# A change to a kernel

A Trainium2 kernel in raw Bass. Each change is traced through the code before it is run; then its result is given, and at the end why.

## The inputs

From the reference program:

~~~python
D_MODEL = 1024
BATCH = 1
SEQ = 512
DEPTH = 1
HGRN_HEADS = 4
HGRN_HEAD_DIM = 128
HGRN_WIDTH = HGRN_HEADS * HGRN_HEAD_DIM
HGRN_CHUNK = 64
FOX_HEADS = 8
FOX_HEAD_DIM = 64
FOX_WIDTH = FOX_HEADS * FOX_HEAD_DIM
FOX_QBLOCK = 128
PEER_HEADS = 8
PEER_DK = 256
PEER_DK_HALF = PEER_DK // 2
N_KEYS = 128
N_EXPERTS = N_KEYS * N_KEYS
PEER_TOPK = 16
PEER_CHUNK = 128
RMS_EPS = 1e-6
_IN_SIZES = (HGRN_WIDTH, HGRN_WIDTH, HGRN_WIDTH, HGRN_WIDTH,
             FOX_WIDTH, FOX_WIDTH, FOX_WIDTH, FOX_HEADS,
             D_MODEL, D_MODEL)
IN_WIDTH = sum(_IN_SIZES)
IN_SPLITS = tuple(int(v) for v in np.cumsum(_IN_SIZES)[:-1])
kernel_name = "hgrn2_fox_gated_peer_block"
_drawn_inputs = setup_inputs
def setup_inputs(seed: int = 0) -> dict:
    key = jax.random.key(seed)
    ks = jax.random.split(key, 16)
    f32 = jnp.float32
    nrm = lambda k, shape, s: jax.random.normal(k, shape, f32) * s
    return {
        "x": nrm(ks[0], (BATCH, SEQ, D_MODEL), 1.0),
        "norm_mix_w": 1.0 + nrm(ks[1], (DEPTH, D_MODEL), 0.02),
        "w_in": nrm(ks[2], (DEPTH, D_MODEL, IN_WIDTH), D_MODEL ** -0.5),
        "hgrn_lb_logits": nrm(ks[3], (DEPTH + 1, HGRN_WIDTH), 0.5),
        "hgrn_norm_w": 1.0 + nrm(ks[4], (DEPTH, HGRN_WIDTH), 0.02),
        "fox_f_bias": 2.0 + nrm(ks[5], (DEPTH, FOX_HEADS), 0.5),
        "w_branch_hgrn": nrm(ks[6], (DEPTH, HGRN_WIDTH, D_MODEL), HGRN_WIDTH ** -0.5),
        "w_branch_fox": nrm(ks[7], (DEPTH, FOX_WIDTH, D_MODEL), FOX_WIDTH ** -0.5),
        "w_out": nrm(ks[8], (DEPTH, D_MODEL, D_MODEL), D_MODEL ** -0.5),
        "norm_ffn_w": 1.0 + nrm(ks[9], (DEPTH, D_MODEL), 0.02),
        "peer_w_q": nrm(ks[10], (DEPTH, D_MODEL, PEER_HEADS * PEER_DK), D_MODEL ** -0.5),
        "peer_sub_keys": nrm(ks[11], (DEPTH, PEER_HEADS, 2, N_KEYS, PEER_DK_HALF), PEER_DK_HALF ** -0.5),
        "peer_u": nrm(ks[12], (DEPTH, N_EXPERTS, D_MODEL), D_MODEL ** -0.5),
        "peer_v": nrm(ks[13], (DEPTH, N_EXPERTS, D_MODEL), 0.5),
        "norm_final_w": 1.0 + nrm(ks[14], (D_MODEL,), 0.02),
    }
def setup_inputs(seed=0):
    import zlib
    import numpy as np
    out = dict(_drawn_inputs(seed))
    spreads = {}
    factors = {'hgrn_norm_w': 3.012, 'norm_final_w': 2.874}
    for name, (base, spread) in spreads.items():
        noise = np.random.default_rng([zlib.crc32(name.encode()), seed]).standard_normal(out[name].shape)
        drawn = base * np.exp(spread * noise) if base else spread * noise
        out[name] = __import__('jax').numpy.asarray(drawn.astype(out[name].dtype))
    for name, factor in factors.items():
        out[name] = (out[name] * factor).astype(out[name].dtype)
    return out
~~~

## The kernel

This version passes the check below. Parts that the changes do not touch are left out, as marked.

~~~python
import concourse.bass as bass
from concourse import mybir
from contextlib import ExitStack
F32 = mybir.dt.float32
F32R = mybir.dt.float32r
BF16 = mybir.dt.bfloat16
U32 = mybir.dt.uint32
ALU = mybir.AluOpType
ACT = mybir.ActivationFunctionType
AX = mybir.AxisListType
P = 128
D = 1024
T = 512
KD = D // P
NT = T // P
HH, HF = 4, 8
DHF = 64
PH = 8
NK = 128
NC = NK
TOPK = 16
EPS = 1e-6
W = KD * P
LOWEST = -3.0e38
RAW, SPL, RING = 4, 8, 4
LEAD = 4
LOAD_LEAD = 7
# ... lines 28 to 42 left out
NQ = PH * 2
U0 = WQ0 + NQ
V0 = U0 + NC
N_UNITS = V0 + NC
# ... lines 47 to 53 left out
TB = 32
QUAD = 4
TS = 3
DT = T - P
S0 = TS * P
TILES = [3, 0, 1, 2]
SLOTS = PH * TOPK
# ... lines 61 to 66 stand in the diff
    lo = 2 * (n - HG_STEP0)
    return [e for e in (lo, lo + 1) if 0 <= e < EV * HH]
def exp_slot(e):
    return ((e // EV) * LEVELS + e % EV) % 3
def spl_slot(n):
    return n % SPL if n < U0 else n % RING
def spl_before(n):
    return max([m for m in range(max(0, n - SPL), n) if spl_slot(m) == spl_slot(n)], default=None)
def build(nc, xT, w_in, norm_mix, lb_logits, hgrn_norm, fox_bias, w_a, w_b, w_out, norm_ffn, w_q, keys,
# ... lines 76 to 81 left out
    def sb(ctx, name, shape, dt=F32):
        return ctx.enter_context(nc.sbuf_tensor(name, shape, dt))
    def sem(name):
        return outer.enter_context(nc.semaphore(name))
    with outer:
        raw = sb(outer, "raw", [P, RAW, W])
        spl_a = sb(outer, "spl_a", [P, 2, RING, W], F32R)
        act = sb(outer, "act", [P, 2, KD, T], F32R)
        ab = sb(outer, "ab", [P, KD, T])
        cst = sb(outer, "cst", [P, 3, P])
        nrm = sb(outer, "nrm", [P, 4, KD])
        ident, ones = cst[:, 0, :], cst[:, 2, :]
        bank = [outer.enter_context(nc.psum_tensor(f"bank{i}", [P, T], F32)) for i in range(6)]
# ... lines 95 to 102 left out
        hi_done, lo_done, unit_used = sem("hi_done"), sem("lo_done"), sem("unit_used")
# ... lines 104 to 117 left out
        def load_unit(sp, n):
            if n >= RAW:
                sp.wait_ge(lo_done, n - RAW + 1)
            s = n % RAW
            if BR0 <= n < WO0:
                c = (n - BR0) * P
                dst = raw[:, s, :].rearrange("p (k c) -> p k c", k=KD)
                sp.dma_start(dst[:, 0:4, :], w_a[:, c:c + P].rearrange("(k p) c -> p k c", p=P)) \
                    .then_inc(unit_loaded[s], 16)
                sp.dma_start(dst[:, 4:8, :], w_b[:, c:c + P].rearrange("(k p) c -> p k c", p=P)) \
                    .then_inc(unit_loaded[s], 16)
            elif n < U0:
                sp.dma_start(raw[:, s, :].rearrange("p (k c) -> p k c", k=KD), unit_source(n)) \
                    .then_inc(unit_loaded[s], 16)
            else:
                sp.dma_start(raw[:, s, :], unit_source(n)).then_inc(unit_loaded[s], 16)
# ... lines 134 to 137 left out
        def split_hi(eng, n):
            s = n % RAW
            eng.wait_ge(unit_loaded[s], 16 * loads_before(n, s))
            if spl_before(n) is not None:
                eng.wait_ge(unit_used, last_step(spl_before(n)) + 1)
            eng.activation(spl(n, 0, slice(0, W)), raw[:, s, :], ACT.Copy).then_inc(hi_done, 1)
        def split_lo(eng, n):
            eng.wait_ge(hi_done, n + 1)
            eng.tensor_tensor(spl(n, 1, slice(0, W)), raw[:, n % RAW, :],
                              spl(n, 0, slice(0, W)).bitcast(F32), ALU.subtract).then_inc(lo_done, 1)
# ... lines 148 to 151 left out
        def unit_product(out, n, src, chunks=None, cols=slice(0, T)):
            for k in range(KD):
                if chunks:
                    chunks[0].wait_ge(chunks[1], k + 1)
                c = slice(k * P, (k + 1) * P)
                ins = passes(out, spl(n, 0, c), spl(n, 1, c), src[:, 0, k, cols], src[:, 1, k, cols],
                             k == 0, k == KD - 1)
            return ins
        ctx = ExitStack()
        with ctx:
# ... lines 162 to 206 left out
            block = ctx.enter_context(nc.Block())
# ... lines 208 to 210 left out
            def _(sp):
# ... lines 212 to 234 left out
            def _(pool):
                pool.memset(ones_row[:, :], 1.0).then_inc(pool_zero, 1)
                pool.memset(s_diag[:, :, :], 0.0).then_inc(pool_zero, 1)
                pool.memset(head_row[:, :, :], 0.0).then_inc(pool_zero, 1)
                pool.memset(negc3[:, :], 0.0).then_inc(pool_zero, 1)
                pool.wait_ge(consts_in, 16)
                pool.tensor_copy(masked[:, :, :], cst[:, 0:2, :]).then_inc(pool_zero, 1)
                pool.wait_ge(mask_in, 16)
                pool.tensor_copy(masks[:, :, :].rearrange("p l t -> p (l t)"), probs[:, 0:8 * P]) \
                    .then_inc(pool_zero, 1)
                for n in range(LEAD):
                    split_lo(pool, n)
                for n in range(N_IN):
                    split_lo(pool, n + LEAD)
# ... lines 249 to 285 left out
            def _(act_e):
                act_e.wait_ge(pool_zero, 1)
                act_e.activation(stat[:, 0, :], ones_row[:, 0:4], ACT.Sqrt)
                for k in range(0, KD, 2):
                    act_e.wait_ge(x_in[k // 2], 16)
                    act_e.activation(kc[:, k, :], late[:, k, :], ACT.Square).then_inc(squares[0], 1)
                split_hi(act_e, 0)
                act_e.wait_ge(mean_ready, 1)
                act_e.activation(lev[:, 1, :], lev[:, 0, :], ACT.Sqrt).then_inc(root_ready, 1)
                for k in range(KD):
                    act_e.wait_ge(xn_ready, k + 1)
                    act_e.activation(act[:, 0, k, :], late[:, k, :], ACT.Copy).then_inc(xn_hi, 1)
# ... lines 298 to 301 left out
                for n in range(N_IN):
                    split_hi(act_e, n + LEAD)
                    pr = bank[n % 2]
                    act_e.wait_ge(unit_used, n + 1)
# ... lines 306 to 311 left out
                    elif n < FV0:
                        act_e.activation(hv[:, n - HI0, :], pr[:, :], ACT.Copy).then_inc(proj_out[n % 2], 1)
                    elif n < FF0:
                        act_e.activation(fv[:, n - FV0, :], pr[:, :], ACT.Copy).then_inc(proj_out[n % 2], 1)
# ... lines 316 to 320 left out
                    elif n < GA0:
                        act_e.activation(fk[:, n - FK0, :], pr[:, :], ACT.Copy).then_inc(proj_out[n % 2], 1)
                    elif n < HG0:
# ... lines 324 to 326 left out
                        act_e.activation(spill[:, g % 2, :], pr[:, :], ACT.Copy).then_inc(proj_out[n % 2], 1)
# ... lines 328 to 346 left out
                    if 0 <= h < 2 * HF:
                        if h % 2 == 0:
                            act_fox_exp(act_e, h // 2)
                        else:
                            for j in range(4):
# ... lines 352 to 354 left out
                                act_e.activation(probs_t[:, PT_OFF[j]:PT_OFF[j] + PT_LEN[j]],
                                                 fox_tr_bank(j), ACT.Copy).then_inc(fx_trout, 1)
                    if n == 34:
                        for h in range(HH):
                            act_e.wait_ge(hg_post, EV * (h + 1))
                            act_e.activation(kk[:, h, :], ab[:, h, :], ACT.Square).then_inc(on_sq, 1)
                    if n == 36:
                        for h in range(HH):
                            act_e.wait_ge(on_mean, h + 1)
                            act_e.activation(cum[:, h, :], cum[:, h, :], ACT.Sqrt).then_inc(on_root, 1)
            @block.vector
            def _(dve):
# ... lines 367 to 466 left out
                for n in range(N_IN):
# ... lines 468 to 528 left out
                    if n == 35:
                        for h in range(HH):
                            dve.wait_ge(on_mm, h + 1)
                            dve.tensor_scalar(cum[:, h, :], bank[2 + h % 2][:, :], 1.0 / P, EPS,
                                              ALU.mult, ALU.add).then_inc(on_mean, 1)
# ... lines 534 to 547 left out
            def _(pe):
# ... lines 549 to 553 left out
                def project(n):
                    pe.wait_ge(lo_done, last_step(n) + 1)
# ... lines 556 to 558 left out
                    if HI0 <= n < FF0:
                        i, s0 = n % 4, (n & ~3) % SPL
                        t = slice(i * P, (i + 1) * P)
                        half = spl_a if s0 < RING else spl_b
# ... lines 563 to 568 left out
                    ins.then_inc(unit_used, 1)
# ... lines 570 to 657 left out
        ctx = ExitStack()
        with ctx:
# ... lines 660 to 682 left out
            block = ctx.enter_context(nc.Block())
# ... lines 684 to 688 left out
            def _(sp):
# ... lines 690 to 715 left out
            def _(pool):
                for n in range(BR0, U0):
                    split_lo(pool, n + LEAD)
            @block.scalar
            def _(act_e):
                for k in range(KD):
                    act_e.activation(abs_[:, 0, k, :], ab[:, k, :], ACT.Copy).then_inc(ab_hi, 1)
                for n in range(BR0, U0):
                    split_hi(act_e, n + LEAD)
                    if n < WO0:
# ... lines 726 to 730 left out
                        act_e.activation(act[:, 0, c, :], mbuf[:, c % 2, :], ACT.Copy).then_inc(m_hi, 1)
                    elif n < WQ0:
# ... lines 733 to 736 left out
                        act_e.activation(sqb[:, c % 2, :], ab[:, c, :], ACT.Square).then_inc(h_sq, 1)
                        act_e.wait_ge(hw_ready, c + 1)
                        act_e.activation(abs_[:, 0, c, :], mbuf[:, c % 2, :], ACT.Copy).then_inc(hw_hi, 1)
                    else:
                        k = n - WQ0
                        if k == 0:
                            act_e.wait_ge(h_mean, 1)
                            act_e.activation(nb[:, 1, :], nb[:, 0, :], ACT.Sqrt).then_inc(h_root, 1)
                        if k < KD:
                            act_e.wait_ge(x2_ready, k + 1)
                            act_e.activation(act[:, 0, k, :], mbuf[:, k % 2, :], ACT.Copy).then_inc(x2_hi, 1)
            @block.vector
            def _(dve):
# ... lines 750 to 753 left out
                for c in range(KD):
                    dve.wait_ge(sg_ready, c + 1)
                    dve.wait_ge(unit_used, BR0 + c + 1)
# ... lines 757 to 766 left out
                for c in range(KD):
                    dve.wait_ge(xres_in[c % 2], 16 * (c // 2 + 1))
                    dve.wait_ge(unit_used, WO0 + c + 1)
# ... lines 770 to 780 left out
                dve.tensor_scalar(nb[:, 0, :], bank[6][:, :], 1.0 / D, EPS, ALU.mult, ALU.add).then_inc(h_mean, 1)
# ... lines 782 to 791 left out
                for j in range(NQ):
                    dve.wait_ge(unit_used, WQ0 + j + 1)
# ... lines 794 to 811 left out
            def _(pe):
                for c in range(KD):
                    n = BR0 + c
                    pe.wait_ge(lo_done, n + 1)
# ... lines 816 to 823 left out
                    ins.then_inc(unit_used, 1)
# ... lines 825 to 828 left out
                for c in range(KD):
                    n = WO0 + c
                    pe.wait_ge(lo_done, n + 1)
                    if c >= 2:
                        pe.wait_ge(h_ready, c - 1)
                    unit_product(bank[4 + c % 2][:, :], n, act, (pe, m_lo) if c == 0 else None) \
                        .then_inc(unit_used, 1)
# ... lines 836 to 848 left out
                def token_rows(k):
                    pe.wait_ge(x2_ready, k + 1)
                    nc.tensor.transpose(x_rows[:, k // 4, k % 4 * P:(k % 4 + 1) * P],
                                        mbuf[:, k % 2, S0:S0 + P], ident).then_inc(x2_tr, 1)
                for j in range(NQ):
                    n = WQ0 + j
                    pe.wait_ge(lo_done, n + 1)
                    if j >= 2:
                        pe.wait_ge(qt_ready, j - 1)
                    unit_product(bank[j % 2][:, :], n, abs_, (pe, hw_lo) if j == 0 else None).then_inc(unit_used, 1)
# ... lines 859 to 871 left out
        rows = sb(outer, "rows", [P, ROWS, D])
        expert = sb(outer, "expert", [P, SLOTS], U32)
        z_row = sb(outer, "z_row", [P, SLOTS])
        g_row = sb(outer, "g_row", [P, SLOTS])
        a_row = sb(outer, "a_row", [P, SLOTS])
        v_rows = v_tab.rearrange("a b d -> (a b) d")
        mix_in = [sem("mix_in0"), sem("mix_in1")]
        gelu_stored = [sem(f"gelu_stored{i}") for i in range(4)]
        expert_ready = sem("expert_ready")
# ... lines 881 to 891 stand in the diff
        def gather(pool, g):
            if g < SLOTS:
                pool.wait_ge(expert_ready, g // (2 * TOPK) + 1)
            if g >= ROWS:
                pool.wait_ge(row_used, g - ROWS + 1)
            s = g % SLOTS
            pool.indirect_dma_start(out=rows[:, g % ROWS, :], out_offset=None,
                                    in_=u_rows[:, :] if g < SLOTS else v_rows,
                                    in_offset=bass.IndirectOffsetOnAxis(ap=expert[:, s:s + 1], axis=0)) \
                .then_inc(row_in[g % ROWS], 16)
        def u_dot(dve, g, x):
            row = rows[:, g % ROWS, :]
            dve.wait_ge(row_in[g % ROWS], 16 * (g // ROWS + 1))
            dve.scalar_tensor_tensor(out=row, in0=row, scalar=1.0, in1=x, op0=ALU.mult, op1=ALU.mult,
                                     accum_out=z_row[:, g:g + 1]).then_inc(row_used, 1)
# ... lines 907 to 929 stand in the diff
            tchain = sem("tchain")
            hot_ready, hotg_ready = sem("hot_ready"), sem("hotg_ready")
            quad_done = sem("quad_done")
            quad_out = sem("quad_out")
            stage_stored = [sem("stage_stored0"), sem("stage_stored1")]
            def small(at):
                return bank[3][:, at:at + 4 * TOPK]
# ... lines 937 to 987 stand in the diff
                    split_lo(pool, U0 + LEAD + j)
# ... lines 989 to 996 stand in the diff
                    n = U0 + j
                    split_hi(act_e, n + LEAD)
                    for i in range(NT):
                        if EXP_AT[i] == j:
                            act_e.wait_ge(tk_shift, i + 1)
                            act_e.activation(slot[:, i % 2, 2, :, :], slot[:, i % 2, 2, :, :], ACT.Exp) \
                                .then_inc(tk_exp, 1)
                    act_e.wait_ge(unit_used, n + 1)
                    if j >= 4:
                        act_e.wait_ge(gelu_stored[j % 4], 16 * (j // 4))
                    act_e.activation(gl[:, j % 4, :], bank[j % 2][:, 0:DT], ACT.Gelu).then_inc(z_free, 1)
                    for q in range(NQUAD):
# ... lines 1009 to 1011 left out
                        act_e.wait_ge(quad_done, q + 1)
                        if at == 0 and b >= 2:
                            act_e.wait_ge(stage_stored[b % 2], 16 * (b // 2))
                        act_e.activation(stage[:, b % 2, :, at:at + QUAD],
                                         bank[4 + q % 2][:, :].rearrange("p (t c) -> p c t", t=QUAD),
                                         ACT.Copy).then_inc(quad_out, 1)
                        if at == TB - QUAD:
                            act_e.wait_ge(quad_out, q + 1)
                            act_e.dma_start(dense_d[b, :, :], stage[:, b % 2, :, :].rearrange("p c t -> p (c t)")) \
                                .then_inc(stage_stored[b % 2], 16)
                    for q in range(NQUAD):
                        if quad_chunk(q) == j + 1:
                            act_e.wait_ge(hot_ready, q + 1)
                            for t in range(QUAD):
                                col = q * QUAD + t
                                ins = act_e.activation(hot[:, q % HOTS, 1, t, :], hot[:, q % HOTS, 1, t, :],
                                                       ACT.Copy, scale=slot_t[:, 2, col:col + 1])
# ... lines 1029 to 1037 stand in the diff
                made = [0, 0]
                def mark(ins):
                    count[0] += 1
                    ins.then_inc(tchain, 1)
                def settle(hold=False):
                    dve.wait_ge(tchain, count[0])
                    if hold:
                        dve.nop(nofuse=True)
                def dots(n):
                    for g in range(made[0], made[0] + n):
                        u_dot(dve, g, x_rows[:, :, :].rearrange("p b t -> p (b t)"))
                    made[0] += n
                def quads(n):
                    for q in range(made[1], made[1] + n):
                        if q >= HOTS:
                            dve.wait_ge(quad_done, q - HOTS + 1)
                        cols = slice(q * QUAD, (q + 1) * QUAD)
                        dve.tensor_tensor(hot[:, q % HOTS, :, :, :],
                                          iota.unsqueeze(1).unsqueeze(1).to_broadcast([P, 2, QUAD, NK]),
                                          slot_t[:, 0:2, cols].unsqueeze(3).to_broadcast([P, 2, QUAD, NK]),
                                          ALU.is_equal).then_inc(hot_ready, 1)
                    made[1] += n
# ... lines 1060 to 1066 left out
                def top16(lists, n, m, x):
                    rest = [knock[:, l * n:(l + 1) * n] for l in range(len(lists))]
                    for values, index, src in lists:
                        ins = dve.max(values[:, 0:8], src)
                    mark(ins)
                    fill(m, x)
                    settle(hold=True)
                    for values, index, src in lists:
                        dve.max_index(index[:, 0:8], values[:, 0:8], src)
                    for (values, index, src), left in zip(lists, rest):
                        ins = dve.match_replace(left, values[:, 0:8], src, LOWEST)
                    mark(ins)
                    fill(m, x + 1)
                    settle(hold=True)
                    for (values, index, src), left in zip(lists, rest):
                        ins = dve.max(values[:, 8:16], left)
                    mark(ins)
                    fill(m, x + 2) if len(lists) == 4 else None
                    settle(hold=True)
                    for (values, index, src), left in zip(lists, rest):
                        ins = dve.max_index(index[:, 8:16], values[:, 8:16], left)
                    mark(ins)
                def retrieve_pair(i, p):
                    m = 4 * i + p
# ... lines 1091 to 1099 stand in the diff
                    mark(dve.tensor_tensor(cand[:, :, :, :],
                                           top_v[:, :, 0, :].unsqueeze(3).to_broadcast([P, 2, TOPK, TOPK]),
                                           top_v[:, :, 1, :].unsqueeze(2).to_broadcast([P, 2, TOPK, TOPK]),
                                           ALU.add))
                    fill(m, 3)
                    settle(hold=True)
                    top16([(pair_v[:, i % 2, h + a, :], pair_i[:, a, :],
                            cand[:, a, :, :].rearrange("p a b -> p (a b)")) for a in range(2)], TOPK * TOPK, m, 4)
# ... lines 1108 to 1128 left out
                def expert_rows(p):
                    h = slice(2 * p, 2 * p + 2)
                    mark(dve.scalar_tensor_tensor(out=expert_f[:, :, :], in0=slot[:, 0, 0, h, :],
                                                  scalar=float(NC), in1=slot[:, 0, 1, h, :],
                                                  op0=ALU.mult, op1=ALU.add))
                    settle()
                    dve.tensor_copy(expert[:, 2 * p * TOPK:(2 * p + 2) * TOPK],
                                    expert_f[:, :, :].rearrange("p h k -> p (h k)")).then_inc(expert_ready, 1)
                def shift(i):
                    dve.tensor_tensor(slot[:, i % 2, 2, :, :], pair_v[:, i % 2, :, :],
                                      pair_v[:, i % 2, :, 0:1].to_broadcast([P, PH, TOPK]), ALU.subtract) \
                        .then_inc(tk_shift, 1)
                def normalise(i):
                    e = slot[:, i % 2, 2, :, :]
                    dve.wait_ge(tk_exp, i + 1)
                    mark(dve.tensor_reduce(gsum[:, 0, :], e, AX.X, ALU.add))
                    settle()
                    mark(dve.reciprocal(gsum[:, 1, :], gsum[:, 0, :]))
                    settle()
                    gates = e if i else g_row[:, :].rearrange("p (h k) -> p h k", h=PH)
                    dve.tensor_tensor(gates, e, gsum[:, 1, :].unsqueeze(2).to_broadcast([P, PH, TOPK]), ALU.mult) \
                        .then_inc(tk_slots, 1)
                def slots_out(i):
                    if i == 0:
                        return
                    dve.wait_ge(tk_tr, i)
                    cols = slice(TILES[i] * P, (TILES[i] + 1) * P)
# ... lines 1156 to 1268 stand in the diff
                        dve.wait_ge(mix_in[half], 32 * (j // 8 + 1))
                    if j >= 2:
                        dve.wait_ge(a_lo, j - 1)
                    dve.tensor_tensor(aw[:, j % 2, :].rearrange("p (b t) -> p b t", t=TB),
                                      gelu_in[:, half, j % 4, :].rearrange("p (b t) -> p b t", t=TB),
# ... lines 1274 to 1280 stand in the diff
                    row = rows[:, g % ROWS, :]
                    dve.wait_ge(row_in[g % ROWS], 16 * (g // ROWS + 1))
                    if s < 2:
                        dve.tensor_scalar(acc[:, s, :], row, a_row[:, s:s + 1], None, ALU.mult) \
                            .then_inc(row_used, 1)
                    else:
                        dve.wait_ge(row_used, g - 1)
# ... lines 1288 to 1298 stand in the diff
                    for s in range(min(SLOTS, j * SLOTS // ROW_STEPS), min(SLOTS, (j + 1) * SLOTS // ROW_STEPS)):
                        add_row(SLOTS + s)
                    if j + 2 < NC:
                        weight_lo(j + 2)
                    if V0 + LEAD + j < N_UNITS:
                        split_lo(dve, V0 + LEAD + j)
                for c in range(KD):
                    dve.wait_ge(bank_final, c + 1)
                    dve.tensor_tensor(ab[:, c, :], bank[c][:, :], ab[:, c, :], ALU.add).then_inc(f_h, 1)
                dve.wait_ge(f_ms, 5)
                dve.tensor_scalar(fnb[:, 0, :], bank[0][:, :], 1.0 / D, EPS, ALU.mult, ALU.add).then_inc(f_mean, 1)
                dve.wait_ge(f_root, 1)
                dve.reciprocal(fnb[:, 0, :], fnb[:, 1, :]).then_inc(f_inv, 1)
                dve.wait_ge(f_inv, 1)
                for c in range(KD):
                    dve.scalar_tensor_tensor(out=ab[:, c, :], in0=ab[:, c, :], scalar=nrm[:, 2, c:c + 1],
                                             in1=fnb[:, 0, :], op0=ALU.mult, op1=ALU.mult).then_inc(f_out, 1)
            @block.tensor
            def _(pe):
                def mean_square(i):
                    pe.wait_ge(f_pair if i < 3 else f_sq, i + 1 if i < 3 else i + 4)
# ... lines 1320 to 1332 stand in the diff
                                mean_square(d - 5)
                    if j < NC - 1:
                        ins.then_inc(unit_used, 1)
                    if j == NC - 3:
                        pe.wait_ge(row_used, 2 * SLOTS)
                        for d in range(KD):
                            c = slice(d * P, (d + 1) * P)
                            for half in range(2):
                                nc.tensor.matmul(bank[d][:, S0:S0 + P], acc[:, half, c], ident,
                                                 start=False, stop=False)
                mean_square(3)
                mean_square(4)
# ... lines 1345 to 1387 left out
    build(nc, yT=y, **args)
    r = run_bass_kernel_spmd(nc, [{"in_" + n: a for n, a in arrays.items()}], core_ids=[0])
    return c(np.asarray(r.results[0]["out_yT"]).T)[None]
~~~

## The check

Each version is built for the chip and then run in the instruction-level simulator with its race detector on. The run must end, and the outputs must be finite and agree with the reference within bounds. A version can fail by a data race, a semaphore race, a deadlock, NaN or inf, wrong values, a read of memory that it has not written, or a refusal by the build. The simulator fills memory that was never written with NaN and refuses most reads of bytes that still belong to an earlier tile. The race detector takes semaphore waits and drains, with what follows from them, as order. Queue order serves between TensorE's matmuls and transposes, except in the row-tile case below; on another engine it does not order a compute instruction's write after an earlier compute instruction's read, whatever the distance. It also counts as data races, when nothing orders them, two engines on one PSUM bank and 32-partition quadrant, reads included; two matmuls from different row tiles of one tiling mode into one bank and quadrant; and two Pool instructions in which different Q7 cores both read or both write the same 16 partitions, the cores being counted from each operand's start partition. A wait on an engine's compute instruction covers its earlier compute instructions. Most reads of SBUF or PSUM bytes last written under another tensor's name are refused, padding included.

## Change 1, to the kernel above

~~~diff
--- before.py
+++ after.py
@@ -61,6 +61,8 @@
 ROWS = 6
 NQUAD = DT // QUAD
 HOTS = 4
+PAIRS = 3
+AWS = 3
 def exp_events(e):
     return (e // EV) * 8 + min(e % EV, 7) + (1 if e % EV > EV_OFFX else 0)
 def hgrn_slots(n):
@@ -881,11 +883,15 @@
         row_in = [sem(f"row_in{i}") for i in range(ROWS)]
         row_used = sem("row_used")
         z_gelu, a_ready = sem("z_gelu"), sem("a_ready")
-        def mix(sp, part_no):
+        def mix_gates(sp, part_no):
             half = part_no % 2
             sp.dma_start(gates_in[:, half, :, :, :].rearrange("p b c t -> p b (c t)"),
                          dense_d[:, :, part_no * (4 * TB):(part_no + 1) * (4 * TB)].rearrange("b p x -> p b x")) \
                 .then_inc(mix_in[half], 16)
+        def mix_gelu(sp, part_no):
+            half = part_no % 2
+            for s in range(4):
+                sp.wait_ge(gelu_stored[s], 16 * (part_no + 1))
             sp.dma_start(gelu_in[:, half, :, :],
                          gelu_d[part_no * 4:part_no * 4 + 4, :, :].rearrange("c p t -> p c t")) \
                 .then_inc(mix_in[half], 16)
@@ -907,23 +913,31 @@
         ctx = ExitStack()
         with ctx:
             gl = sb(ctx, "gl", [P, 4, DT])
-            knock = sb(ctx, "knock", [P, 4 * NK])
-            cand = sb(ctx, "cand", [P, 2, TOPK, TOPK])
+            fpair = gl[:, :, :].rearrange("p g t -> p (g t)").rearrange("p (i t) -> p i t", i=3)
+            lists = sb(ctx, "lists", [P, 8 * NK])
+            knock = lists[:, 0:4 * NK]
+            cand = lists[:, 4 * NK:8 * NK].rearrange("p (h a b) -> p h a b", h=2, a=TOPK)
+            pick = lists[:, :].rearrange("p (l a b) -> p l a b", l=4, a=TOPK)
             top_v = sb(ctx, "top_v", [P, 2, 2, TOPK])
             top_i = sb(ctx, "top_i", [P, 2, 2, TOPK], U32)
             pair_v = sb(ctx, "pair_v", [P, 2, PH, TOPK])
             pair_i = sb(ctx, "pair_i", [P, 2, TOPK], U32)
             rank_f = sb(ctx, "rank_f", [P, 2, 2, TOPK])
-            pick = sb(ctx, "pick", [P, 4, TOPK, TOPK])
             slot = sb(ctx, "slot", [P, 2, 3, PH, TOPK])
             gsum = sb(ctx, "gsum", [P, 2, PH])
             expert_f = sb(ctx, "expert_f", [P, 2, TOPK])
             slot_t = sb(ctx, "slot_t", [P, 3, DT])
             iota_f = sb(ctx, "iota_f", [P, P])
-            scb = sb(ctx, "scb", [P, 4, 2, 2, NK])
+            scb = sb(ctx, "scb", [P, PAIRS, 2, 2, NK])
+            aw = scb[:, :, :, :, :].rearrange("p m h s k -> p (m h s k)")[:, 0:2 * DT].rearrange("p (j t) -> p j t", j=2)
             hot = sb(ctx, "hot", [P, HOTS, 2, QUAD, NK])
+            hot_words = hot[:, :, :, :, :].rearrange("p q s t k -> p (q s t k)")
+            acc = hot_words[:, 0:2 * D].rearrange("p (h d) -> p h d", h=2)
+            fnb = hot_words[:, 2 * D:2 * D + 2 * T].rearrange("p (h t) -> p h t", h=2)
+            fsq = raw[:, :, :].rearrange("p r w -> p (r w)").rearrange("p (k t) -> p k t", k=KD)
+            aws = sb(ctx, "aws", [P, 2, AWS, DT], F32R)
             iota_in, iota_ready = sem("iota_in"), sem("iota_ready")
-            sc_loaded = [sem(f"sc_loaded{i}") for i in range(4)]
+            sc_loaded = [sem(f"sc_loaded{i}") for i in range(PAIRS)]
             heads_read = sem("heads_read")
             z_free = sem("z_free")
             tk_shift, tk_exp, tk_slots, tk_tr = sem("tk_shift"), sem("tk_exp"), sem("tk_slots"), sem("tk_tr")
@@ -937,51 +951,69 @@
             iota = bank[3][:, 0:P]
             rank = small(P).bitcast(U32).rearrange("p (a s k) -> p a s k", a=2, s=2)
             key_f = small(P + 4 * TOPK).rearrange("p (a s k) -> p a s k", a=2, s=2)
-            SCORES_AT = [0, 0, 0, 0, 12, 17, 22, 27, 33, 38, 44, 49, 55, 61, 67, 73]
-            EXP_AT = [24, 46, 69, 91]
-            SLOTS_AT = [None, 48, 72, 91]
-            GATHER_AT = [7, 7, 8, 8, 9, 10, 12, 13, 14, 15, 17, 18, 19, 20, 21, 22, 23, 25, 25, 26, 27, 28, 29, 30,
-                         31, 31, 33, 33, 34, 35, 36, 37, 38, 39, 40, 41, 41, 42, 44, 45, 45, 47, 48, 48, 50, 51,
-                         52, 53, 55, 55, 57, 58, 59, 60, 61, 62, 63, 65, 66, 67, 68, 69, 71, 72, 73, 74, 75, 76,
-                         78, 78, 80, 81, 82, 83, 84, 85, 86, 87, 88, 89, 90, 91, 91, 91, 92, 92, 95, 95, 96, 96,
-                         97, 97, 98, 98, 99, 99, 100, 100, 101, 101, 103, 103, 105, 105, 106, 106, 108, 108, 110,
-                         110, 111, 111, 113, 113, 114, 114, 116, 116, 117, 117, 118, 118, 118, 118, 119, 119, 119,
-                         119, 121, 121, 123, 123, 124, 124]
-            MIX_AT = 121
-            PAIR_DOTS = [0, 3, 4, 4, 6, 6, 6, 6, 6, 5, 5, 5, 5, 5, 5, 5]
+            GATES_MIX_AT, GELU_MIX_AT = [119, 122], [120, 123]
+            SCORES_AT = [0, 0, 0, 8, 14, 19, 24, 30, 35, 41, 46, 52, 58, 64, 70, 76]
+            EXP_AT = [22, 45, 67, 89]
+            SLOTS_AT = [None, 47, 70, 89]
+            GATHER_AT = [6, 6, 6, 7, 8, 8, 10, 11, 13, 14, 15, 16, 17, 18, 20, 21, 22, 23, 24, 25, 26, 27, 28, 28,
+                         29, 30, 31, 32, 33, 34, 35, 36, 37, 38, 39, 39, 40, 42, 42, 43, 45, 46, 47, 48, 49, 50,
+                         52, 54, 55, 56, 58, 59, 60, 62, 63, 65, 66, 67, 69, 70, 72, 73, 75, 76, 77, 79, 80, 81,
+                         82, 83, 84, 85, 87, 88, 88, 88, 89, 89, 90, 91, 91, 92, 92, 93, 94, 94, 95, 95, 96, 97,
+                         97, 98, 98, 99, 100, 100, 101, 101, 102, 103, 103, 104, 104, 105, 106, 106, 107, 107, 108,
+                         109, 109, 110, 110, 111, 112, 112, 113, 113, 114, 114, 115, 115, 116, 117, 117, 118, 118,
+                         119, 121, 121, 122, 123, 123, 124]
+            PAIR_DOTS = [0, 2, 4, 4, 6, 6, 6, 6, 6, 4, 4, 4, 4, 4, 4, 4]
             PAIR_QUADS = [0, 0, 0, 0, 0, 0, 0, 0, 0, 8, 8, 8, 8, 8, 8, 8]
             PIECES = 8
             def quad_chunk(q):
                 if q < 32:
-                    return 52 + 22 * q // 32
-                return 75 + 17 * (q - 32) // 32 if q < 64 else 93 + 3 * (q - 64) // 4
+                    return 51 + 22 * q // 32
+                return 73 + 17 * (q - 32) // 32 if q < 64 else 91 + 3 * (q - 64) // 4
+            a_mult, a_hi, a_lo = sem("a_mult"), sem("a_hi"), sem("a_lo")
+            bank_final = sem("bank_final")
+            f_h, f_sq, f_ms, f_mean, f_root, f_inv, f_out, stored = (
+                sem("f_h"), sem("f_sq"), sem("f_ms"), sem("f_mean"), sem("f_root"), sem("f_inv"),
+                sem("f_out"), sem("stored"))
+            f_pair = sem("f_pair")
+            ROW_STEPS = 122
             block = ctx.enter_context(nc.Block())
             @block.sync
             def _(sp):
                 def scores(m):
-                    if m >= 4:
-                        sp.wait_ge(heads_read, m - 3)
-                    sp.dma_start(scb[:, m % 4, :, :, :].rearrange("p h s k -> p (h s) k"),
+                    if m >= PAIRS:
+                        sp.wait_ge(heads_read, m - PAIRS + 1)
+                    sp.dma_start(scb[:, m % PAIRS, :, :, :].rearrange("p h s k -> p (h s) k"),
                                  scores_d[TILES[m // 4], :, 4 * (m % 4):4 * (m % 4) + 4, :]) \
-                        .then_inc(sc_loaded[m % 4], 16)
+                        .then_inc(sc_loaded[m % PAIRS], 16)
                 for s in range(2):
                     sp.wait_ge(sc_stored[s], 16 * (NQ // 2))
                 scores(0)
                 sp.dma_start(iota_f[:, :], c_iota).then_inc(iota_in, 16)
-                for m in range(1, 4):
+                for m in range(1, PAIRS):
                     scores(m)
-                for j in range(NC):
-                    for m in range(4, 16):
+                for j in range(2 * NC):
+                    for m in range(PAIRS, 16):
                         if SCORES_AT[m] == j:
                             scores(m)
-                    if j == MIX_AT:
+                    if j == GATES_MIX_AT[0]:
                         for half in range(2):
                             sp.wait_ge(stage_stored[half], 16 * (DT // TB // 2))
-                        for s in range(4):
-                            sp.wait_ge(gelu_stored[s], 16 * 2)
-                        mix(sp, 0)
-                        mix(sp, 1)
-                    load_unit(sp, U0 + LOAD_LEAD + j)
+                    for part_no in range(2):
+                        if GATES_MIX_AT[part_no] == j:
+                            mix_gates(sp, part_no)
+                        if GELU_MIX_AT[part_no] == j:
+                            mix_gelu(sp, part_no)
+                    if U0 + LOAD_LEAD + j < N_UNITS:
+                        load_unit(sp, U0 + LOAD_LEAD + j)
+                    part_no = (j - NC) // 4 + 2
+                    if j >= NC and j % 4 == 2 and part_no < NC // 4:
+                        sp.wait_ge(a_mult, 4 * (part_no - 2) + 4)
+                        mix_gates(sp, part_no)
+                        mix_gelu(sp, part_no)
+                for c in range(KD):
+                    sp.wait_ge(f_out, c + 1)
+                    sp.dma_start(yT[c * P:(c + 1) * P, :], ab[:, c, :]).then_inc(stored, 16)
+                sp.wait_ge(stored, 16 * KD)
             @block.gpsimd
             def _(pool):
                 for j in range(NC):
@@ -989,8 +1021,19 @@
                     for g in range(len(GATHER_AT)):
                         if GATHER_AT[g] == j:
                             gather(pool, g)
+                for g in range(len(GATHER_AT), 2 * SLOTS):
+                    gather(pool, g)
+                for i in range(3):
+                    pool.wait_ge(f_sq, 2 * i + 2)
+                    pool.tensor_tensor(fpair[:, i, :], fsq[:, 2 * i, :], fsq[:, 2 * i + 1, :], ALU.add) \
+                        .then_inc(f_pair, 1)
             @block.scalar
             def _(act_e):
+                def weight_hi(j):
+                    act_e.wait_ge(a_mult, j + 1)
+                    if j >= AWS:
+                        act_e.wait_ge(unit_used, V0 + j - AWS + 1)
+                    act_e.activation(aws[:, 0, j % AWS, :], aw[:, j % 2, :], ACT.Copy).then_inc(a_hi, 1)
                 act_e.wait_ge(iota_in, 16)
                 act_e.activation(iota, iota_f[:, :], ACT.Copy).then_inc(iota_ready, 1)
                 for j in range(NC):
@@ -1029,9 +1072,22 @@
                             ins.then_inc(hotg_ready, 1)
                     act_e.wait_ge(z_free, j + 1)
                     act_e.dma_start(gelu_d[j, :, :], gl[:, j % 4, :]).then_inc(gelu_stored[j % 4], 16)
-                    if j == NC - 2:
+                    if j == NC - 3:
                         act_e.wait_ge(row_used, SLOTS)
                         act_e.activation(a_row[:, :], z_row[:, :], ACT.Gelu).then_inc(z_gelu, 1)
+                    if j == NC - 2:
+                        weight_hi(0)
+                        weight_hi(1)
+                for j in range(NC):
+                    if j + 2 < NC:
+                        weight_hi(j + 2)
+                    if V0 + LEAD + j < N_UNITS:
+                        split_hi(act_e, V0 + LEAD + j)
+                for c in range(KD):
+                    act_e.wait_ge(f_h, c + 1)
+                    act_e.activation(fsq[:, c, :], ab[:, c, :], ACT.Square).then_inc(f_sq, 1)
+                act_e.wait_ge(f_mean, 1)
+                act_e.activation(fnb[:, 1, :], fnb[:, 0, :], ACT.Sqrt).then_inc(f_root, 1)
             @block.vector
             def _(dve):
                 count = [0]
@@ -1091,9 +1147,9 @@
                     h = 2 * p
                     out = slot[:, i % 2, :, :, :]
                     ranks = iota[:, 0:TOPK].unsqueeze(1).unsqueeze(1).to_broadcast([P, 4, TOPK, TOPK])
-                    dve.wait_ge(sc_loaded[m % 4], 16 * (m // 4 + 1))
+                    dve.wait_ge(sc_loaded[m % PAIRS], 16 * (m // PAIRS + 1))
                     dve.nop(nofuse=True)
-                    top16([(top_v[:, a, side, :], top_i[:, a, side, :], scb[:, m % 4, a, side, :])
+                    top16([(top_v[:, a, side, :], top_i[:, a, side, :], scb[:, m % PAIRS, a, side, :])
                            for a in range(2) for side in range(2)], NK, m, 0)
                     settle()
                     dve.tensor_copy(key_f[:, :, :, :], top_i[:, :, :, :]).then_inc(heads_read, 1)
@@ -1156,113 +1212,6 @@
                     mark(dve.tensor_copy(slot_t[:, :, cols],
                                          bank[2][:, 0:3 * P].rearrange("p (a t) -> p a t", a=3)))
                     settle()
-                dve.wait_ge(iota_ready, 1)
-                for i in range(NT):
-                    for p in range(PH // 2):
-                        if i and p == 1:
-                            slots_out(i - 1)
-                        retrieve_pair(i, p)
-                        if i == 0:
-                            expert_rows(p)
-                    shift(i)
-                quads(8)
-                dots(2)
-                normalise(NT - 1)
-                dots(2)
-                slots_out(NT - 1)
-                for _ in range(16):
-                    quads(2)
-                    dots(2)
-                dots(SLOTS - made[0])
-                assert made == [SLOTS, NQUAD], made
-                dve.wait_ge(z_gelu, 1)
-                dve.tensor_tensor(a_row[:, :], a_row[:, :], g_row[:, :], ALU.mult) \
-                    .then_inc(a_ready, 1)
-            @block.tensor
-            def _(pe):
-                for j in range(NC):
-                    n = U0 + j
-                    pe.wait_ge(lo_done, n + 1)
-                    if j >= 2:
-                        pe.wait_ge(z_free, j - 1)
-                    unit_product(bank[j % 2][:, 0:DT], n, act, cols=slice(0, DT)).then_inc(unit_used, 1)
-                    for q in range(NQUAD):
-                        if quad_chunk(q) != j:
-                            continue
-                        pe.wait_ge(hotg_ready, q + 1)
-                        if q >= 2:
-                            pe.wait_ge(quad_out, q - 1)
-                        for t in range(QUAD):
-                            ins = nc.tensor.matmul(bank[4 + q % 2][:, t * P:(t + 1) * P], hot[:, q % HOTS, 0, t, :],
-                                                   hot[:, q % HOTS, 1, t, :], start=True, stop=True)
-                        ins.then_inc(quad_done, 1)
-                    for i in range(1, NT):
-                        if SLOTS_AT[i] == j:
-                            pe.wait_ge(tk_slots, i + 1)
-                            for a in range(3):
-                                ins = nc.tensor.transpose(bank[2][:, a * P:(a + 1) * P],
-                                                          slot[:, i % 2, a, :, :].rearrange("p h k -> p (h k)"), ident)
-                            ins.then_inc(tk_tr, 1)
-        ctx = ExitStack()
-        with ctx:
-            fnb = sb(ctx, "fnb", [P, 2, T])
-            fpair = sb(ctx, "fpair", [P, 3, T])
-            fsq = raw[:, :, :].rearrange("p r w -> p (r w)").rearrange("p (k t) -> p k t", k=KD)
-            aw = sb(ctx, "aw", [P, 2, DT])
-            aws = sb(ctx, "aws", [P, 2, 4, DT], F32R)
-            acc = sb(ctx, "acc", [P, 2, D])
-            a_mult, a_hi, a_lo = sem("a_mult"), sem("a_hi"), sem("a_lo")
-            bank_final = sem("bank_final")
-            f_h, f_sq, f_ms, f_mean, f_root, f_inv, f_out, stored = (
-                sem("f_h"), sem("f_sq"), sem("f_ms"), sem("f_mean"), sem("f_root"), sem("f_inv"),
-                sem("f_out"), sem("stored"))
-            f_pair = sem("f_pair")
-            ROW_STEPS = 122
-            block = ctx.enter_context(nc.Block())
-            @block.sync
-            def _(sp):
-                for s in range(4):
-                    sp.wait_ge(gelu_stored[s], 16 * (NC // 4))
-                for j in range(NC):
-                    n = V0 + LOAD_LEAD + j
-                    if n < N_UNITS:
-                        load_unit(sp, n)
-                    if j % 4 == 2 and j // 4 + 2 < NC // 4:
-                        sp.wait_ge(a_mult, j + 2)
-                        mix(sp, j // 4 + 2)
-                for c in range(KD):
-                    sp.wait_ge(f_out, c + 1)
-                    sp.dma_start(yT[c * P:(c + 1) * P, :], ab[:, c, :]).then_inc(stored, 16)
-                sp.wait_ge(stored, 16 * KD)
-            @block.gpsimd
-            def _(pool):
-                for g in range(len(GATHER_AT), 2 * SLOTS):
-                    gather(pool, g)
-                for i in range(3):
-                    pool.wait_ge(f_sq, 2 * i + 2)
-                    pool.tensor_tensor(fpair[:, i, :], fsq[:, 2 * i, :], fsq[:, 2 * i + 1, :], ALU.add) \
-                        .then_inc(f_pair, 1)
-            @block.scalar
-            def _(act_e):
-                def weight_hi(j):
-                    act_e.wait_ge(a_mult, j + 1)
-                    if j >= 4:
-                        act_e.wait_ge(unit_used, V0 + j - 3)
-                    act_e.activation(aws[:, 0, j % 4, :], aw[:, j % 2, :], ACT.Copy).then_inc(a_hi, 1)
-                weight_hi(0)
-                weight_hi(1)
-                for j in range(NC):
-                    if j + 2 < NC:
-                        weight_hi(j + 2)
-                    if V0 + LEAD + j < N_UNITS:
-                        split_hi(act_e, V0 + LEAD + j)
-                for c in range(KD):
-                    act_e.wait_ge(f_h, c + 1)
-                    act_e.activation(fsq[:, c, :], ab[:, c, :], ACT.Square).then_inc(f_sq, 1)
-                act_e.wait_ge(f_mean, 1)
-                act_e.activation(fnb[:, 1, :], fnb[:, 0, :], ACT.Sqrt).then_inc(f_root, 1)
-            @block.vector
-            def _(dve):
                 def weight(j):
                     half = j // 4 % 2
                     if j % 4 == 0:
@@ -1274,7 +1223,7 @@
                                       gates_in[:, half, :, j % 4, :], ALU.mult).then_inc(a_mult, 1)
                 def weight_lo(j):
                     dve.wait_ge(a_hi, j + 1)
-                    dve.tensor_tensor(aws[:, 1, j % 4, :], aw[:, j % 2, :], aws[:, 0, j % 4, :].bitcast(F32),
+                    dve.tensor_tensor(aws[:, 1, j % AWS, :], aw[:, j % 2, :], aws[:, 0, j % AWS, :].bitcast(F32),
                                       ALU.subtract).then_inc(a_lo, 1)
                 def add_row(g):
                     s = g - SLOTS
@@ -1288,11 +1237,34 @@
                         dve.scalar_tensor_tensor(out=acc[:, s % 2, :], in0=row, scalar=a_row[:, s:s + 1],
                                                  in1=acc[:, s % 2, :], op0=ALU.mult, op1=ALU.add) \
                             .then_inc(row_used, 1)
+                dve.wait_ge(iota_ready, 1)
+                for i in range(NT):
+                    for p in range(PH // 2):
+                        if i and p == 1:
+                            slots_out(i - 1)
+                        retrieve_pair(i, p)
+                        if i == 0:
+                            expert_rows(p)
+                    shift(i)
+                quads(8)
+                dots(4)
+                normalise(NT - 1)
+                dots(2)
+                slots_out(NT - 1)
+                for step in range(16):
+                    quads(2)
+                    dots(2 + step % 2)
+                dots(SLOTS - made[0])
+                assert made == [SLOTS, NQUAD], made
                 weight(0)
                 weight(1)
                 weight_lo(0)
                 weight_lo(1)
+                dve.wait_ge(z_gelu, 1)
+                dve.tensor_tensor(a_row[:, :], a_row[:, :], g_row[:, :], ALU.mult) \
+                    .then_inc(a_ready, 1)
                 dve.wait_ge(a_ready, 1)
+                dve.wait_ge(lo_done, V0 + LEAD)
                 for j in range(NC):
                     if j + 2 < NC:
                         weight(j + 2)
@@ -1320,13 +1292,41 @@
                     x = fpair[:, i, :] if i < 3 else fsq[:, i + 3, :]
                     nc.tensor.matmul(bank[0][:, :], ones, x, start=i == 0, stop=i == 4).then_inc(f_ms, 1)
                 for j in range(NC):
+                    n = U0 + j
+                    pe.wait_ge(lo_done, n + 1)
+                    if j >= 2:
+                        pe.wait_ge(z_free, j - 1)
+                    unit_product(bank[j % 2][:, 0:DT], n, act, cols=slice(0, DT)).then_inc(unit_used, 1)
+                    for q in range(NQUAD):
+                        if quad_chunk(q) != j:
+                            continue
+                        pe.wait_ge(hotg_ready, q + 1)
+                        if q >= 2:
+                            pe.wait_ge(quad_out, q - 1)
+                        for t in range(QUAD):
+                            ins = nc.tensor.matmul(bank[4 + q % 2][:, t * P:(t + 1) * P], hot[:, q % HOTS, 0, t, :],
+                                                   hot[:, q % HOTS, 1, t, :], start=True, stop=True)
+                        ins.then_inc(quad_done, 1)
+                    for i in range(1, NT):
+                        if SLOTS_AT[i] == j:
+                            pe.wait_ge(tk_slots, i + 1)
+                            for a in range(3):
+                                ins = nc.tensor.transpose(bank[2][:, a * P:(a + 1) * P],
+                                                          slot[:, i % 2, a, :, :].rearrange("p h k -> p (h k)"), ident)
+                            ins.then_inc(tk_tr, 1)
+                for j in range(NC):
                     n = V0 + j
                     pe.wait_ge(lo_done, n + 1)
                     pe.wait_ge(a_lo, j + 1)
-                    for d in range(KD):
+                    if j == 0:
+                        pe.wait_ge(quad_out, NQUAD)
+                        pe.wait_ge(row_used, SLOTS)
+                    for d in (2, 3, 4, 5, 6, 7, 0, 1) if j == 0 else range(KD):
+                        if j == 0 and d < 2:
+                            pe.wait_ge(z_free, NC - 1 + d)
                         c = slice(d * P, (d + 1) * P)
                         ins = passes(bank[d][:, 0:DT], spl(n, 0, c), spl(n, 1, c),
-                                     aws[:, 0, j % 4, :], aws[:, 1, j % 4, :], j == 0, j == NC - 1)
+                                     aws[:, 0, j % AWS, :], aws[:, 1, j % AWS, :], j == 0, j == NC - 1)
                         if j == NC - 1:
                             ins.then_inc(bank_final, 1)
                             if d >= 5:
~~~

### Trace

1. Hunks in order.
   - Constants: `PAIRS = 3`, `AWS = 3`.
   - `mix` becomes `mix_gates` and `mix_gelu`, both on `mix_in`; the second waits on `gelu_stored`.
   - Views: `knock`, `cand`, `pick` on `lists`; `aw` on `scb`; `acc`, `fnb` on `hot`; `fpair` on `gl`. `aws` has three slots.
   - Schedules and `PAIR_DOTS` change.
   - SP runs one loop of `2 * NC`. Pool, ACT, DVE and PE carry the former last block's work in this block.
   - DVE gains `wait_ge(lo_done, V0 + LEAD)`. PE gains waits on `quad_out`, `row_used`, `z_free` at V step 0, in bank order 2..7, 0, 1.

2. View sizes in words. `lists` has 1024: `knock` 0..511, `cand` 512..1023, `pick` 4·256 = 1024. `scb` has 3·512 = 1536, and `aw` uses 768. `hot` slots have 1024 words, so `acc` covers slots 0 and 1 and `fnb` slot 2. `gl` has 1536 = 3·512 for `fpair`. All fit, and each view keeps its parent's tensor name.

3. Can `pick` overwrite `knock` or `cand` while a DVE read is open? The last `max_index` of `top16` is marked. Its index must be converted before a comparison against ranks can be made, and lines 1108 to 1128 are left out. The next printed `knock` write is `match_replace`, behind `settle(hold=True)` on a later `max`, which covers earlier `pick` reads. The next `cand` write comes later still. No printed line shows a hazard.

4. Score ring. `scores(m)` waits for `heads_read` at `m - PAIRS + 1`. For m=3 that is 1: pair 0 finished with slot 0. For m=15 it is 13, pair 12, slot 0. The DVE waits `16 * (m // 3 + 1)`: 16 for m=0, 32 for m=3, 96 for m=15. The increments on one semaphore are ordered through that wait.

5. Does the new schedule deadlock? Pool held at gather chunk G has already split unit U0+4+G, so PE can reach G+4 and SP iteration G+2.
   - Gather g needs dot g−6. Dots before pairs 3, 4, 9, 12, 15: 6, 10, 40, 52, 64. Gathers 12, 16, 46, 58, 70 are at 17, 22, 52, 69, 84, against scores at 8, 14, 41, 58, 76. Clear.
   - The reverse, SP held at `scores(m)`: m=8 at 35 needs about dot 18, gathered at 24; m=15 at 76 needs about dot 53, gathered at 62. Clear.

6. Quads and slots. ACT at chunk−1 waits for `hot_ready`. Quad 0 has chunk 51, so ACT 50, after the PE transpose at 47. Quad 32 has chunk 73, after the transpose at 70. Quad 56 has chunk 73+408//32 = 85, so ACT 84; it follows pair 15, whose dot 67 is gathered at 81. Quad 63 has chunk 89, ACT 88; it needs quad 59, chunk 87, and no fourth exp. The fourth exp is at ACT 89, and its `split_hi` needs PE unit 89, which is issued before PE's wait for `tk_slots`. `normalise(3)` then releases PE.
   Later step k=15: quad 94 has chunk 113, and dots before it end at 110, gathered at 109. Its quad 91 has chunk 111, and gather 117 is at 113. No cycle.

7. Counts. `GATHER_AT` has 24+22+22+22+19+18+7 = 134 entries. Gather 127 is at 119 and 128..133 are at 121..124, each waiting for `row_used` at g−5. Dots: 68 in pairs, 4, 2, then 40, then 14: 128. Quads: 56+8+32 = 96. The assertion holds.

8. SP at 119 waits for all stage stores. Quad 95 has chunk 91+93//4 = 114, and those early chunks are already loaded, so ACT gets there. At 120 part 0 needs `gelu_stored` 16, at 123 part 1 needs 32. For j=NC+2, part 2 waits for `a_mult` 4, so half 0 is free. Each half gets 32 per part, and its next pair of increments is behind the earlier wait.

9. ACT at 125 waits for 128 dots, and at 126 for `weight(0)`, which needs only `mix_in[0]` and finished DVE work. DVE does the weights before waiting for `z_gelu`, already issued at 125. The lack of the old block boundary thus adds no cycle here.

10. Does `acc` overwrite `hot` slots still read by PE for quads 92 and 93? The last DVE ring wait reaches only `quad_done` 92, covering 0..91. The longer chain closes it: quad 95, `quad_done`, ACT copy, `stage_stored`, SP, gates DMA, `mix_in[0]`, `weight(0)`, `add_row`. `fnb` comes later. `aw` over `scb` follows all settled score reads.
   For `fpair` over `gl`, part 31 waits for `gelu_stored` 512 on all four; its `mix_in` reaches DVE, then `f_h`, `f_sq` and Pool. Every store has ended.

11. Are two engines on `lo_done` ordered? Pool ends at unit V0+3, and DVE waits for V0+4 before its first `split_lo`. This closes the semaphore suspicion. `unit_used` stays with PE and `hi_done` with ACT.

12. PSUM at V step 0. Banks 4 and 5: `quad_out` 96. `x_rows`, whose allocation is left out: `row_used` 128 covers its dots. Banks 2 and 3: PE's `a_lo` 1 follows `slots_out` and every quad on DVE. Bank 0: `z_free` 127, the read of chunk 126; bank 1: 128. The Trainium skill's PSUM page says `first_mm` clears a bank's bits, so at step 0 the unwritten columns 384..511 are cleared too and the later identity matmul overwrites first.

13. `aws` ring: `weight_hi(3)` waits for `unit_used` V0+1, product 0 done; `weight_hi(127)` waits for V0+125, product 124. `weight_lo` follows through `a_hi`. In DVE iteration j, ACT needs product j−1, which needs `a_lo` j from iteration j−2. The split for V0+4+j needs product j, served by iteration j−1. No cycle.

14. Space. Against the former larger context: `lists` saves 4096 bytes, `scb` 2048, and `aws` adds 9216: growth 3072 bytes. Outer allocations are left out, so the total cannot be formed. This remains an open risk.

15. Forecast: no certain fault appears. The riskiest new access is `acc` over `hot` slots 0 and 1, closed by `stage_stored` through `mix_in[0]`. The residue is space and the hidden `pick` lines.

Verdict before the run: it passes the check (chance of passing: 83 in 100).

### Result

The version passed the check. It also gave the right result on a Trainium2 chip.

## Why change 1 passed

A near version failed with a semaphore race:

~~~text
SemaphoreRace: DVE (I-11114) increments semaphore 105:lo_done from 209 to 210 and is not ordered after SP (I-5200)'s wait for it >= 207, which can be met by Pool (I-6583) (incremented it to 207) and also by this update: on hardware the wait may pass after either.
~~~

From that version to this one:

~~~diff
--- before.py
+++ after.py
@@ -1265,4 +1265,5 @@
                     .then_inc(a_ready, 1)
                 dve.wait_ge(a_ready, 1)
+                dve.wait_ge(lo_done, V0 + LEAD)
                 for j in range(NC):
                     if j + 2 < NC:
~~~

The handover of `lo_done` from Pool to DVE was the easiest place to break, because one block now holds both engines' splits. Pool's last split is unit V0+3, giving `V0 + LEAD`; DVE then runs `split_lo(dve, V0 + LEAD + j)`. The added `dve.wait_ge(lo_done, V0 + LEAD)` puts every Pool increment before DVE's first.

Without it, DVE is held only indirectly. Its split of V0+4 waits for `hi_done`; ACT's split there waits for the product of V0, which needs `lo_done` at V0+1. That leaves Pool's splits of V0+1, V0+2 and V0+3 unordered with it. The message fits: DVE's update 209 to 210 can meet SP's wait for 207 in place of Pool's. V0, not printed, is 205: 210 is unit V0+4 and 207 is unit V0+1. SP's wait is `sp.wait_ge(lo_done, n - RAW + 1)`, which guards a `raw` slot that Pool may still be reading.

The deciding rule is in the message: a wait must not be open to an increment by another engine that is ordered neither after the wait nor after the increments the wait counts. That DVE overtakes Pool in practice is not run. The other risk, `acc` over `hot`, is closed by the chain from `stage_stored` through `mix_in`.

The trace in hindsight. The forecast was right. Step 11 decided it: "Pool ends at unit V0+3, and DVE waits for V0+4" names the handover and the line whose absence gives the near version's message. Step 10 closes the `acc` overlay correctly; `quad_done` 92 covers quads 0..91 only.

Step 13 has two false counts, both harmless. "`a_lo` j from iteration j−2" should be iteration j−3, since `weight_lo(j + 2)` runs in iteration j and `a_lo` j is complete after `weight_lo(j-1)`. "served by iteration j−1" should be j−2, where `weight_lo(j)` runs. The waits are still met earlier, so no cycle appears.

Steps 3 and 14 rested on left-out lines. The result settles both doubts: the `pick` overlay and the space were accepted.

To carry over. When blocks are merged and a counting semaphore passes from one engine's increments to another's, check that the second engine first waits for the first engine's final count; indirect waits through the products may cover only part of it.
